# A change to a kernel

A Trainium2 kernel in raw Bass. Each change is traced through the code before it is run; then its result is given, and at the end why.

## The inputs

From the reference program:

~~~python
D_MODEL = 1024
BATCH = 1
SEQ = 1024
DEPTH = 1
MEM_LEN = 256
HEAD_DIM = 64
SWA_HEADS = 8
SWA_KV_HEADS = 2
WINDOW = 128
BLOCK = 128
N_BUCKETS = 32
MAX_DISTANCE = 128
GLA_HEADS = 4
GLA_DK = 32
GLA_DV = 64
GLA_RANK = 16
GLA_TAU = 16.0
GLA_CHUNK = 32
MEM_HEADS = 4
D_FF = 2816
EPS = 1e-6
SWA_Q_W = SWA_HEADS * HEAD_DIM
SWA_KV_W = SWA_KV_HEADS * HEAD_DIM
GLA_QK_W = GLA_HEADS * GLA_DK
GLA_V_W = GLA_HEADS * GLA_DV
MEM_Q_W = MEM_HEADS * HEAD_DIM
MIX_W = SWA_Q_W + GLA_V_W + MEM_Q_W
IN_SIZES = (SWA_Q_W, SWA_KV_W, SWA_KV_W, GLA_QK_W, GLA_QK_W, GLA_V_W, GLA_V_W, GLA_RANK, MEM_Q_W)
IN_W = SWA_Q_W + 2 * SWA_KV_W + 2 * GLA_QK_W + 2 * GLA_V_W + GLA_RANK + MEM_Q_W
kernel_name = "hymba_swa_sink_gla_memxattn_macaron"
_drawn_inputs = setup_inputs
def setup_inputs(seed: int = 0) -> dict:
    key = jax.random.key(seed)
    ks = jax.random.split(key, 24)
    L, D = DEPTH, D_MODEL
    return {
        "x": _normal(ks[0], (BATCH, SEQ, D), 1.0),
        "mem": _normal(ks[1], (BATCH, MEM_LEN, D), 1.0),
        "ffn1_norm": _gain(ks[2], (L, D)),
        "ffn1_w_gate": _normal(ks[3], (L, D, D_FF), D ** -0.5),
        "ffn1_w_up": _normal(ks[4], (L, D, D_FF), D ** -0.5),
        "ffn1_w_down": _normal(ks[5], (L, D_FF, D), D_FF ** -0.5),
        "mix_norm": _gain(ks[6], (L, D)),
        "mem_norm": _gain(ks[7], (L, D)),
        "w_in": _normal(ks[8], (L, D, IN_W), D ** -0.5),
        "w_mem_kv": _normal(ks[9], (L, D, 2 * MEM_Q_W), D ** -0.5),
        "swa_q_norm": _gain(ks[10], (L, HEAD_DIM)),
        "swa_k_norm": _gain(ks[11], (L, HEAD_DIM)),
        "swa_sinks": _normal(ks[12], (L, SWA_HEADS), 0.5),
        "rel_bias": _normal(ks[13], (N_BUCKETS, SWA_HEADS), 0.2),
        "gla_w_gate_up": _normal(ks[14], (L, GLA_RANK, GLA_QK_W), GLA_RANK ** -0.5),
        "gla_b_gate": _normal(ks[15], (L, GLA_QK_W), 0.01),
        "gla_out_norm": _gain(ks[16], (L, GLA_DV)),
        "mem_q_norm": _gain(ks[17], (L, HEAD_DIM)),
        "mem_k_norm": _gain(ks[18], (L, HEAD_DIM)),
        "w_out": _normal(ks[19], (L, MIX_W, D), MIX_W ** -0.5),
        "ffn2_norm": _gain(ks[20], (L, D)),
        "ffn2_w_gate": _normal(ks[21], (L, D, D_FF), D ** -0.5),
        "ffn2_w_up": _normal(ks[22], (L, D, D_FF), D ** -0.5),
        "ffn2_w_down": _normal(ks[23], (L, D_FF, D), D_FF ** -0.5),
    }
def setup_inputs(seed=0):
    import zlib
    import numpy as np
    out = dict(_drawn_inputs(seed))
    spreads = {}
    factors = {'mem_norm': 8.0,
     'swa_q_norm': 8.0,
     'swa_k_norm': 8.0,
     'swa_sinks': 64.0,
     'rel_bias': 13.095,
     'gla_b_gate': 43.909,
     'gla_out_norm': 11.306,
     'mem_q_norm': 8.0,
     'mem_k_norm': 8.0,
     'ffn2_norm': 3.103}
    for name, (base, spread) in spreads.items():
        noise = np.random.default_rng([zlib.crc32(name.encode()), seed]).standard_normal(out[name].shape)
        drawn = base * np.exp(spread * noise) if base else spread * noise
        out[name] = __import__('jax').numpy.asarray(drawn.astype(out[name].dtype))
    for name, factor in factors.items():
        out[name] = (out[name] * factor).astype(out[name].dtype)
    return out
~~~

## The kernel

This version passes the check below. Parts that the changes do not touch are left out, as marked.

~~~python
from contextlib import ExitStack
import itertools
import numpy as np
import concourse.bass as bass
from concourse import mybir
F32 = mybir.dt.float32
F32R = mybir.dt.float32r
U8 = mybir.dt.uint8
ALU = mybir.AluOpType
ACT = mybir.ActivationFunctionType
AX = mybir.AxisListType
P = 128
D = 1024
T = 1024
KT = D // P
HALF = 512
# ... lines 17 to 20 left out
KB = 1024
EPS = 1e-6
MEM = 256
NB = T // P
HEAD = 64
SWA_HEADS = 8
# ... lines 27 to 44 left out
PROJ = ["v", "gv0", "gv1", "glr", "gk", "gq", "mv0", "mv1", "mk0", "mk1", "k",
# ... lines 46 to 50 left out
def build(nc, x_in, mem_in, w_gate1, w_up1, w_down1, w_proj, w_mem, w_out, w_gate2, w_up2, w_down2, gains_in,
# ... lines 52 to 54 left out
    with ctx:
        sb = lambda name, shape, dt=F32: ctx.enter_context(nc.sbuf_tensor(name, shape, dt))
        sem = lambda name: ctx.enter_context(nc.semaphore(name))
# ... lines 58 to 64 left out
        eps = sb("eps", [P, 1])
        gains = sb("gains", [P, 3, KT])
        mem_gain = sb("mem_gain", [P, KT])
        head_gains = sb("head_gains", [P, 5])
# ... lines 69 to 141 left out
        bias, Pg0 = place(184 * KB, ("bias", [P, SWA_HEADS, 2 * P], F32), ("Pg0", [P, 4, 2 * P], F32))
        P_of = [Pg0[:], Pg1[:], rstd[:].rearrange("p (h k) -> p h k", h=4)]
        PT = (glu, PT1, glu)
        ps = ctx.enter_context(nc.psum_tensor("ps", [P, 8, HALF], F32))
        BANK_X, BANK_Y, BANK_BIAS, BANK_WARM, BANK_NORM = (0, 2), (1, 3), 4, 5, 6
        WARM = 10
        DOWN_X, DOWN_Y = 4, 0
        NPROJ = len(PROJ)
# ... lines 150 to 157 left out
        p_ready = sem("p_ready")
        (tok_summed, proj_ready, proj_taken, mem_hi_ready, mem_lo_ready, mem_split, mem_summed, mem_rooted, mem_normed, gate_ready,
         gate_biased, gate_min, gate_log, gate_summed, pool_product, diag_summed, diag_taken, head_squared, head_summed,
         head_rooted, head_normed, out_gate_tanh, out_gate_ready, out_added, gla_gated, gla_hi_ready, gla_lo_ready, state_cleared,
         head_inverted) = [sem(n) for n in (
# ... lines 163 to 166 left out
        scored, probs_ready, inverted, scaled, turned, pt_ready, values_done, shifted, sums_ready = [sem(n) for n in (
# ... lines 168 to 300 left out
        def split_hi(act, f, r, j):
# ... lines 302 to 307 left out
            nc.scalar.activation(part_hi_of(f, r, j), part_source(f, r, j), ACT.Copy).then_inc(part_hi, 1)
# ... lines 309 to 320 left out
        def head_op_hi(act, f, u):
# ... lines 322 to 325 left out
            nc.scalar.activation(unit_slot(u)[:, 0, :], w_of(x, q), ACT.Copy).then_inc(op_hi, 1)
# ... lines 327 to 374 left out
        def head_gated(dve, f, h, a, at, out_):
# ... lines 376 to 381 left out
            nc.vector.tensor_tensor(out_[:], ps[:, pair_bank(h, a, 1), :], at[:], ALU.mult).then_inc(acted, 1)
# ... lines 383 to 404 left out
        def split_op_hi(act, f, i, e):
# ... lines 406 to 413 left out
            nc.scalar.activation(ring[:, e % RING, 0, :], op_source(e), ACT.Copy).then_inc(op_hi, 1)
# ... lines 415 to 457 left out
        def ffn_tensor(pe, f):
            b = Base(f)
            def body(i, first, last):
                n = b.pair + i
                for pos, (name, r) in enumerate(PRODUCTS):
                    for x in range(2):
# ... lines 464 to 481 left out
                        bank = (BANK_X if name in ("P1", "P6", "P7", "P4") else BANK_Y)[x]
# ... lines 483 to 510 left out
        def ffn_scalar(act, f):
            b = Base(f)
            def copy_x(i, x, done, dst, free):
# ... lines 514 to 518 left out
                nc.scalar.activation(dst[:], ps[:, BANK_X[x], :], ACT.Copy).then_inc(copied, 1)
# ... lines 520 to 595 left out
        def ffn_vector(dve, f):
# ... lines 597 to 602 left out
            def gated(i, out_, u, g, n_added, n_silu, name, n_t):
# ... lines 604 to 610 left out
                nc.vector.tensor_tensor(out_[:], u, g[:], ALU.mult).then_inc(acted, 1)
# ... lines 612 to 727 left out
        def down_op_hi(act, f, k):
# ... lines 729 to 736 left out
            nc.scalar.activation(down_ring[:, down_slot(k), 0, :], down_source(f, k), ACT.Copy).then_inc(op_hi, 1)
# ... lines 738 to 760 left out
        EVICTS = {"P1": (0, 0, 0, DOWN_X), "P2": (4, 0, 0, DOWN_Y), "P6": (8, 0, 1, DOWN_X), "P7": (12, 1, 1, DOWN_X),
                  "P4": (20, 1, 0, DOWN_X), "P3": (24, 0, 1, DOWN_Y)}
        AT_ONCE = 4
        LATER = {0: EVICTS["P1"], 1: EVICTS["P2"], 2: EVICTS["P6"], AT_ONCE: (16, 1, 1, DOWN_Y)}
# ... lines 765 to 767 left out
        def down_add(dve, f, p, n, mh, h, bank, j):
# ... lines 769 to 779 left out
            nc.vector.scalar_tensor_tensor(out=dst, in0=ps[:, bank + j, :], scalar=0.5, in1=dst,
                                           op0=ALU.mult, op1=ALU.add).then_inc(down_added, 1)
        def down_tensor(pe, f):
            b = Base(f)
            for p, (name, r) in enumerate(DOWN_PRODUCTS):
                bank = DOWN_X if name in ("P1", "P6", "P7", "P4") else DOWN_Y
# ... lines 786 to 816 left out
        def down_vector(dve, f):
# ... lines 818 to 820 left out
            for q in range(DOWN_STEPS):
# ... lines 822 to 827 left out
                if name in ("P4", "P3") and q % PAIRS == PAIRS - 1:
                    n, mh, h, bank = EVICTS[name]
# ... lines 830 to 833 left out
                if q == (AT_ONCE + 1) * PAIRS - 2:
                    n, mh, h, bank = EVICTS["P7"]
# ... lines 836 to 841 left out
                if p in LATER and j < 4:
                    n, mh, h, bank = LATER[p]
# ... lines 844 to 939 left out
        def norm_root(act, n, halves=range(NHALF)):
            for h in halves:
                bank = ps[:, BANK_NORM + h, :]
                act.wait_ge(norm_summed, NHALF * n + h + 1)
                nc.scalar.activation(bank, bank, ACT.Sqrt, bias=eps[:, 0:1], scale=1.0 / D).then_inc(norm_rooted, 1)
# ... lines 945 to 989 left out
        def norm_pool(pool, n):
            started = set()
            for m, h in square_steps(n):
# ... lines 993 to 999 left out
                if h not in started:
                    started.add(h)
                    nc.gpsimd.tensor_scalar(acc, glu[:, c % 2, :], 1.0, 1.0, ALU.mult, ALU.mult).then_inc(sumsq_added, 1)
# ... lines 1003 to 1005 left out
        def unit_sync(sp, u):
            wait(sp, p_ready, u - 2)
            n = PROJ[u] if u < NPROJ else None
            if n is None:
                src = w_out[(u - NPROJ) * P:(u - NPROJ + 1) * P, :]
            elif n in MEM_UNITS:
# ... lines 1012 to 1019 left out
        def unit_scalar(act, u):
            s = u % 3
            act.wait_ge(p_landed[s], 16 * (u // 3 + 1))
            if u < 3:
                act.wait_ge(masks_ready, SPLITS)
                act.wait_ge(spans_stored, 16)
            if u == NPROJ:
                act.wait_ge(span_summed, NB)
            if u == NPROJ + 1:
                act.wait_ge(turned, unit_count(1, NB - 1))
            if u == NPROJ + 2:
                act.wait_ge(values_done, unit_count(1, NB - 1))
            wait(act, proj_ready, unit_free(u))
            nc.scalar.activation(p_hi[:, s, :], p_raw[:, s, :], ACT.Copy).then_inc(p_hi_ready, 1)
        RANK_UNIT = PROJ.index("glr")
        RANK_AT = 4
        def rank_weights(dve):
            s = RANK_UNIT % 3
            dve.wait_ge(p_landed[s], 16 * (RANK_UNIT // 3 + 1))
            nc.vector.tensor_tensor(w_rank[:], p_raw[:, s, :].rearrange("p (k c) -> p k c", c=P)[:, :, 0:RANK_ROWS],
                                    gains[:, 1, :].unsqueeze(2).to_broadcast([P, KT, RANK_ROWS]), ALU.mult
                                    ).then_inc(p_ready, 1)
        def unit_vector(dve, u, engine=None):
            s = u % 3
            dve.wait_ge(p_hi_ready, u + 1 - (u > RANK_UNIT))
            if u == NPROJ:
                dve.wait_ge(k_gated, NB)
                dve.wait_ge(edge_ready, NB)
            if NPROJ < u < NPROJ + 3:
                dve.wait_ge(o_ready, NB)
            (engine or nc.vector).tensor_tensor(p_lo[:, s, :], p_raw[:, s, :], p_hi[:, s, :].bitcast(F32),
                                    ALU.subtract).then_inc(p_ready, 1)
        groups = [("v", t) for t in range(NB)]
        for n in PROJ[3:]:
            if n == "mv0":
                groups += [("mv", 0), ("mv", 1)]
            elif n == "mv1":
                pass
            elif n in ("mk0", "mk1"):
# ... lines 1059 to 1063 left out
        def units_of(name):
            return {"v": [0, 1, 2], "mv": [6, 7]}.get(name) or [PROJ.index(name)]
# ... lines 1066 to 1073 left out
        for m in range(KT):
            last_group[NPROJ + m] = NG + max(out_count(2 * m), out_count(2 * m + 1))
        normed = [("mk0", 0), ("mk1", 0)] + [(n, h) for n in ("k", "q0", "q1", "q2", "q3", "mq0", "mq1")
                                             for h in range(NHALF)]
        def normed_at(i):
            n, h = normed[i]
            cols = slice(h * HALF, (h + 1) * HALF)
            if n[:2] == "mk":
                return mkT[:, int(n[2]), :], head_gains[:, 3:4]
            if n[:2] == "mq":
                return mqT[:, int(n[2]), cols], head_gains[:, 2:3]
            if n[0] == "q":
                return qT[:, int(n[1]), cols], head_gains[:, 0:1]
            return kT[:, cols], head_gains[:, 1:2]
        def width(i):
            return MEM if normed[i][0][:2] == "mk" else HALF
        GLA_OUT = len(normed)
# ... lines 1091 to 1097 stand in the diff
                nc.scalar.activation(square_hi[:, i % 2, 0:w], src, ACT.Square).then_inc(head_squared, 1)
            nc.scalar.activation(head_buffer(i, w), src, ACT.Square).then_inc(head_squared, 1)
        def squared_count(i):
            return 2 + i + min(i + 1, GLA_OUT)
        def head_square_lo(pool, i, w):
            pool.wait_ge(head_squared, squared_count(i))
            nc.gpsimd.tensor_tensor(square_lo[:, i % 2, 0:w], head_buffer(i, w), square_hi[:, i % 2, 0:w].bitcast(F32),
                                    ALU.subtract).then_inc(pool_product, 1)
        def head_sum(pe, i, w):
            if i >= GLA_OUT:
                pe.wait_ge(head_squared, squared_count(i))
                nc.tensor.matmul(head_bank(i, w), head_ones[:, :].bitcast(F32), head_buffer(i, w), start=True,
                                 stop=True).then_inc(head_summed, 1)
                return
            wait(pe, head_normed, i - 1)
            pe.wait_ge(head_squared, squared_count(i))
            nc.tensor.matmul(head_bank(i, w), head_ones[:, :], square_hi[:, i % 2, 0:w], start=True, stop=False)
            pe.wait_ge(pool_product, i + 2)
            nc.tensor.matmul(head_bank(i, w), head_ones[:, :], square_lo[:, i % 2, 0:w], start=False, stop=True
# ... lines 1117 to 1131 stand in the diff
        def delayed(i):
            if i - DELAY < 0:
                return None
            n, h = groups[i - DELAY]
# ... lines 1136 to 1147 left out
        def proj_tensor(pe):
            for i, (n, h) in enumerate(groups):
                us = units_of(n)
                for u in us:
                    pe.wait_ge(p_ready, u + 1)
# ... lines 1153 to 1157 left out
                if i == NG - 1:
                    spans_of(pe, 0)
                    pe.wait_ge(proj_taken, NG - 2)
                    pe.wait_ge(head_normed, len(normed))
# ... lines 1162 to 1167 left out
                for k in range(0 if n == "glr" else KT):
# ... lines 1169 to 1174 left out
                    elif n == "mv":
# ... lines 1176 to 1178 left out
                    elif n in ("mk0", "mk1"):
# ... lines 1180 to 1188 left out
                if i == 1:
                    pe.wait_ge(sumsq_added, sumsq_count(1))
                    pe.wait_ge(down_added, Base(1).evict)
                    for t in range(NB):
# ... lines 1193 to 1196 left out
                if i == NB - 1:
# ... lines 1198 to 1242 left out
        def proj_scalar(act):
# ... lines 1244 to 1250 left out
            nc.scalar.activation(head_ones[:], head_ones_raw[:], ACT.Copy).then_inc(head_squared, 1)
            for i, (n, h) in enumerate(groups):
# ... lines 1253 to 1261 left out
                if small and small[0] == "gate":
                    g = small[1]
                    bank = ps[:, 4 + g, :]
                    act.wait_ge(gate_min, g + 1)
                    nc.scalar.activation(bank, bank, ACT.Abs).then_inc(gate_log, 1)
                    act.wait_ge(gate_log, 3 * g + 1)
                    nc.scalar.activation(bank, bank, ACT.Exp, scale=-1.0).then_inc(gate_log, 1)
                    act.wait_ge(gate_log, 3 * g + 2)
                    nc.scalar.activation(bank, bank, ACT.Ln, bias=ones[:, 0:1]).then_inc(gate_log, 1)
# ... lines 1271 to 1278 left out
        def proj_vector(dve):
            mem_split_vector(dve)
            dve.wait_ge(mem_rooted, 1)
            nc.vector.reciprocal(rstd_tok[:, 0:KT], ps[:, 5, 0:KT]).then_inc(mem_normed, 1)
            dve.wait_ge(mem_normed, 1)
            for i, (n, h) in enumerate(groups):
                if i == 3:
                    norm_recip(dve, 1)
                if i == NB:
                    dve.wait_ge(mem_rooted, 3)
                    nc.vector.reciprocal(rstd_tok[:, KT:KT + 2], ps[:, 5, KT:KT + 2]).then_inc(mem_normed, 1)
                    nc.vector.reciprocal(memT[:, 0, :], ps[:, 4, 0:MEM]).then_inc(mem_normed, 1)
                    dve.wait_ge(mem_normed, 3)
                for u in prefetch.get(i, []):
                    unit_vector(dve, u)
# ... lines 1294 to 1302 left out
                bank = ps[:, proj_bank(i), :]
                cols = slice(h * HALF, (h + 1) * HALF)
                if n == "v":
                    ins = nc.vector.tensor_scalar(vg[:, h, :], bank[:, 0:3 * P], rstd_tok[:, h:h + 1], None, ALU.mult)
                elif n == "mv":
                    ins = nc.vector.tensor_scalar(mv[:, h, :], bank[:, 0:2 * P], rstd_tok[:, KT + h:KT + h + 1], None,
                                                  ALU.mult)
                elif n in ("mk0", "mk1"):
                    ins = nc.vector.tensor_tensor(mkT[:, int(n[2]), :], bank[:, 0:MEM], memT[:, 0, :], ALU.mult)
                elif n == "gq":
                    ins = nc.vector.scalar_tensor_tensor(out=gqk[:, 0, cols], in0=bank, scalar=float(GLA_DK) ** -0.5,
                                                         in1=rstd[:, cols], op0=ALU.mult, op1=ALU.mult)
                elif n == "glr":
                    ins = nc.vector.tensor_tensor(glu[:, h, :], bank, rstd[:, cols], ALU.mult)
                else:
# ... lines 1318 to 1321 left out
                    ins = nc.vector.tensor_tensor(dst, bank, rstd[:, cols], ALU.mult)
# ... lines 1323 to 1336 left out
                elif small:
                    at, gain = normed_at(small[1])
                    head_norm(dve, small[1], at, gain, width(small[1]))
                if i == gi[("q0", 0)]:
                    dve.wait_ge(diag_summed, 1)
                    nc.vector.tensor_copy(diag_of[:].rearrange("p t h -> p (t h)"), ps[:, 6, 0:NB * GLA_HEADS]
                                          ).then_inc(diag_taken, 1)
        prefetch = {}
        for u in range(RANK_UNIT + 1, NPROJ):
# ... lines 1346 to 1349 left out
            return slice(P, 2 * P) if n == 0 else slice(0, 2 * P)
        def key_tiles(n, u):
            return (1,) if n == 0 and u < 2 else (0, 1)
# ... lines 1353 to 1358 stand in the diff
            return 3 * n + u + 1
        def probs_count(u, n):
            return 14 * n + min(5 * u + 5, 14)
# ... lines 1362 to 1367 left out
        def scores(pe, u, n):
            if u == 0:
                wait(pe, probs_ready, probs_count(2, n - 1))
            elif n:
# ... lines 1372 to 1380 left out
        def spans_of(pe, n):
            wait(pe, pt_ready, unit_count(0, n - 1))
# ... lines 1383 to 1389 left out
        def bias_max(dve, u, n):
            dve.wait_ge(scored, unit_count(u, n))
            wait(dve, turned, unit_count(u, n - 1))
            for i in range(4):
                c = 4 * u + i
                s = ps[:, score_bank(u, n) + i // 2, (i % 2) * 2 * P + band(n).start:(i % 2 + 1) * 2 * P]
                nc.vector.tensor_tensor_reduce(out=P_of[u][:, i, band(n)], in0=s, in1=bias[:, swa_head(c), band(n)], scale=1.0,
# ... lines 1397 to 1400 left out
            nc.vector.tensor_scalar(shift[:, hs], row_max[:, hs], -1.0, None, ALU.mult).then_inc(shifted, 1)
# ... lines 1402 to 1405 left out
        def gate_edges(dve, n):
# ... lines 1407 to 1409 left out
            nc.vector.tensor_tensor(edges[:, n % 2, :, :], decays[:, SPLITS:SPLITS + 2, :], gqk[:, :, blk(n)], ALU.mult
                                    ).then_inc(edge_ready, 1)
        def denominators(dve, u, n):
            hs = slice(4 * u, 4 * u + 4)
            dve.wait_ge(probs_ready, probs_count(u, n))
# ... lines 1415 to 1417 left out
            nc.vector.reciprocal(row_inv[:, hs], row_sum[:, hs]).then_inc(inverted, 1)
        def mix_tensor(pe):
# ... lines 1420 to 1427 left out
            def levels(n):
                pe.wait_ge(q_gated, n + 1)
                pe.wait_ge(k_gated, n + 1)
                wait(pe, pt_ready, unit_count(2, n - 1))
# ... lines 1432 to 1439 left out
                        mm = nc.tensor.matmul(to, kg_of(n)[r, l, :], upper(qg[n % 2][r, l, :], l), start=True, stop=True)
                mm.then_inc(level_ready, 1)
            def turn(u, n):
# ... lines 1443 to 1455 stand in the diff
                pe.wait_ge(edge_ready, n + 1)
                pe.wait_ge(level_taken, SPLITS * (n + 1))
                nc.tensor.transpose(ps[:, VALUE_BANK, 0:P], edges[:, n % 2, 1, :], ident[:, :]).then_inc(k_hat_turned, 1)
# ... lines 1459 to 1465 left out
            def gla_out(n):
                pe.wait_ge(level_taken, SPLITS * (n + 1))
                pe.wait_ge(edge_ready, n + 1)
                wait(pe, state_spread, n)
                for h in range(GLA_HEADS):
                    o = ps[h % 2 * GLA_DV:(h % 2 + 1) * GLA_DV, O_BANK, (h // 2) * P:(h // 2 + 1) * P]
                    mm = nc.tensor.matmul(o, vg[:, n, P + h * GLA_DV:P + (h + 1) * GLA_DV], A_T[n % 2][:, h, :],
                                          start=True, stop=n == 0)
                    if n:
                        mm = nc.tensor.matmul(o, state_heads[:, h, :], edges[:, n % 2, 0, :], start=False, stop=True)
                mm.then_inc(o_ready, 1)
            def values(u, n):
                pe.wait_ge(pt_ready, unit_count(u, n))
                if n < NB - 1:
                    pe.wait_ge(state_ready, n + 1)
                tiles = key_tiles(n, u)
                for kt in tiles:
                    for g in range(2):
                        r = slice(g * HEAD, (g + 1) * HEAD)
                        mm = nc.tensor.matmul(ps[r, VALUE_BANK, u * 2 * P:(u + 1) * 2 * P], vg[:, n - 1 + kt, r],
                                              PT[u][:, kt, g * 2 * P:(g + 1) * 2 * P], start=kt == tiles[0], stop=kt == 1)
                mm.then_inc(values_done, 1)
            def mem_values(n):
                pe.wait_ge(pt_ready, unit_count(2, n))
                pe.wait_ge(o_copied, n + 1)
                for t in range(2):
                    for kt in range(2):
                        for a in range(2):
                            r = slice(a * HEAD, (a + 1) * HEAD)
                            at = 2 * P + t * P
                            mm = nc.tensor.matmul(ps[r, O_BANK, at:at + P], mv[:, kt, (2 * t + a) * HEAD:(2 * t + a + 1) * HEAD],
                                                  PT[2][:, kt, (2 * a + t) * P:(2 * a + t + 1) * P],
                                                  start=kt == 0, stop=kt == 1)
                mm.then_inc(values_done, 1)
            for n in range(NB):
                more = n + 1 < NB
# ... lines 1502 to 1505 left out
                levels(n)
                turn(0, n)
                if more:
# ... lines 1509 to 1528 stand in the diff
        FIRST_SQUARE_AT = (NB - 4, NB - 3)
        def mix_scalar(act):
            def gate_decays(n):
# ... lines 1532 to 1536 left out
                nc.scalar.activation(total, ps[:, SPAN_BANK + 1, HALF - 1:HALF], ACT.Copy, scale=1.0 / GLA_TAU
# ... lines 1538 to 1543 left out
                nc.scalar.activation(decays[:, SPLITS + 1, :], ps[:, SPAN_BANK + 1, 3 * P:4 * P], ACT.Exp, bias=total,
                                     scale=-1.0 / GLA_TAU).then_inc(decay_ready, 1)
            def exps(u, n):
                act.wait_ge(shifted, 5 * n + 2 * u + 1)
                for i in range(4):
                    p, c = P_of[u][:, i, band(n)], 4 * u + i
                    nc.scalar.activation(p, p, ACT.Exp, bias=shift[:, c:c + 1], accum_out=row_sum[:, c:c + 1]
                                         ).then_inc(probs_ready, 1)
                act.wait_ge(shifted, 5 * n + 2 * u + 2)
                nc.scalar.activation(sink_exp[:, 4 * u:4 * u + 4], sink_shift[:, 4 * u:4 * u + 4], ACT.Exp
                                     ).then_inc(probs_ready, 1)
            def mem_exps(n):
                act.wait_ge(shifted, 5 * n + 5)
                wait(act, turned, unit_count(2, n - 1))
                for i in range(4):
                    c = 8 + i
                    nc.scalar.activation(P_of[2][:, i, :], ps[:, SCORE_BANK[2] + i // 2, (i % 2) * MEM:(i % 2 + 1) * MEM],
                                         ACT.Exp, bias=shift[:, c:c + 1], accum_out=row_sum[:, c:c + 1]
                                         ).then_inc(probs_ready, 1)
            def pt_copy(u, n):
                act.wait_ge(turned, unit_count(u, n))
                if u == 0:
                    wait(act, values_done, unit_count(2, n - 1))
                elif u == 1:
                    wait(act, values_done, unit_count(1, n - 1))
                else:
# ... lines 1570 to 1577 stand in the diff
                nc.scalar.activation(k_hat_tok[:], ps[:, VALUE_BANK, 0:P], ACT.Copy).then_inc(k_hat_copied, 1)
            def o_copy(n):
                act.wait_ge(o_ready, n + 1)
                nc.scalar.activation(gqk[:, :, blk(n)], ps[:, O_BANK, 0:2 * P].rearrange("p (j t) -> p j t", j=2), ACT.Copy
                                     ).then_inc(o_copied, 1)
            def out_gate(n):
                wait(act, out_gate_ready, n)
                nc.scalar.activation(tanh_of[:], ggT[:, :, blk(n)], ACT.Tanh, scale=0.5).then_inc(out_gate_tanh, 1)
            def first_square(c):
                act.wait_ge(o_copied, NB // 2)
                act.wait_ge(scored, unit_count(1, NB // 2 - 1))
                head_square(act, GLA_OUT + c, gla_item(c)[2], HALF)
            def swa_hi(n):
                act.wait_ge(values_done, unit_count(1, n))
                nc.scalar.activation(hT_hi[:, 0:4, blk(n)], ps[:, VALUE_BANK, :].rearrange("p (j t) -> p j t", j=4), ACT.Copy
                                     ).then_inc(swa_hi_ready, 1)
            def mem_hi(n):
                act.wait_ge(values_done, unit_count(2, n))
                nc.scalar.activation(hT_hi[:, 6:8, blk(n)], ps[:, O_BANK, 2 * P:4 * P].rearrange("p (j t) -> p j t", j=2),
                                     ACT.Copy).then_inc(mem_y_hi_ready, 1)
            gate_decays(0)
            exps(0, 0)
            for n in range(NB):
# ... lines 1601 to 1616 stand in the diff
                    out_gate(n)
                pt_copy(2, n)
                swa_hi(n)
                if n in FIRST_SQUARE_AT:
                    first_square(FIRST_SQUARE_AT.index(n))
                mem_hi(n)
        def mix_vector(dve):
            def mem_max(n):
                dve.wait_ge(scored, unit_count(2, n))
                wait(dve, probs_ready, probs_count(2, n - 1))
                nc.vector.tensor_reduce(shift[:, 8:12], ps[:, SCORE_BANK[2]:SCORE_BANK[2] + 2, :].rearrange(
                    "p a (b k) -> p (a b) k", k=MEM), AX.X, ALU.max, negate=True).then_inc(shifted, 1)
            def mem_denominators(n):
                dve.wait_ge(probs_ready, probs_count(2, n))
                wait(dve, scaled, scaled_count(2, n - 1))
                nc.vector.reciprocal(row_inv[:, 8:12], row_sum[:, 8:12]).then_inc(inverted, 1)
            def gate_q(n):
                dve.wait_ge(decay_ready, 4 * n + 2)
                wait(dve, level_ready, n - 1)
                nc.vector.tensor_tensor(qg[n % 2][:], decays[:, 0:SPLITS, :],
                                        gqk[:, 0, blk(n)].unsqueeze(1).to_broadcast([P, SPLITS, P]), ALU.mult
                                        ).then_inc(q_gated, 1)
            def take_levels(n):
                dve.wait_ge(level_ready, n + 1)
                dve.wait_ge(diag_set, n + 1)
                for l in range(SPLITS):
# ... lines 1643 to 1645 left out
                    mask = masks[:, l, :].rearrange("p (a c) -> p a c", c=c).unsqueeze(1).to_broadcast([P, GLA_HEADS, a, c])
                    got = ps[:, LEVEL_BANK:LEVEL_BANK + GLA_HEADS, l * HEAD:(l + 1) * HEAD].rearrange(
                        "p h (a c) -> p h a c", c=c)
# ... lines 1649 to 1654 stand in the diff
                if n == 0:
                    dve.wait_ge(state_cleared, 1)
                dve.wait_ge(decay_ready, 4 * n + 3)
                nc.vector.scalar_tensor_tensor(out=state[:], in0=state[:], scalar=chunk_decay[:, n:n + 1],
                                               in1=ps[:, VALUE_BANK, P:P + GLA_DV], op0=ALU.mult, op1=ALU.add
                                               ).then_inc(state_ready, 1)
            def gate_out(n):
                dve.wait_ge(out_gate_tanh, n + 1)
                nc.vector.scalar_tensor_tensor(out=ggT[:, :, blk(n)], in0=tanh_of[:], scalar=1.0, in1=ggT[:, :, blk(n)],
                                               op0=ALU.add, op1=ALU.mult).then_inc(out_gate_ready, 1)
# ... lines 1665 to 1675 left out
            for n in range(NB):
                more = n + 1 < NB
                if n:
                    gate_edges(dve, n)
                if not more:
                    gate_out(n - 1)
                denominators(dve, 1, n)
# ... lines 1683 to 1699 stand in the diff
                    denominators(dve, 0, n + 1)
                    mem_max(n + 1)
        def mix_pool(pool):
            def set_diagonal(n):
                wait(pool, o_ready, n - 1)
                nc.gpsimd.tensor_tensor(A_T[n % 2][:], ident[:].unsqueeze(1).to_broadcast([P, GLA_HEADS, P]),
                                        diag_of[:, n, :].unsqueeze(2).to_broadcast([P, GLA_HEADS, P]), ALU.mult
                                        ).then_inc(diag_set, 1)
            def gate_k(n):
                pool.wait_ge(decay_ready, 4 * n + 2)
                wait(pool, level_ready, n - 1)
                nc.gpsimd.tensor_tensor(kg_of(n)[:], decays[:, 0:SPLITS, :],
                                        gqk[:, 1, blk(n)].unsqueeze(1).to_broadcast([P, SPLITS, P]), ALU.mult
                                        ).then_inc(k_gated, 1)
            def scale(u, n):
                pool.wait_ge(inverted, unit_count(u, n))
                at = band(n) if u < 2 else slice(0, MEM)
                for i in range(4):
                    p = P_of[u][:, i, at]
                    nc.gpsimd.tensor_scalar(p, p, row_inv[:, 4 * u + i:4 * u + i + 1], 1.0, ALU.mult, ALU.mult
                                            ).then_inc(scaled, 1)
            def spread_state(n):
                pool.wait_ge(state_ready, n + 1)
                pool.wait_ge(o_ready, n + 1)
                nc.gpsimd.tensor_tensor(state_heads[:], state[:].unsqueeze(1).to_broadcast([P, GLA_HEADS, GLA_DV]),
                                        head_of[:].unsqueeze(2).to_broadcast([P, GLA_HEADS, GLA_DV]), ALU.mult
# ... lines 1726 to 1733 left out
            for n in range(NB):
# ... lines 1735 to 1740 left out
                if n + 1 < NB:
# ... lines 1742 to 1746 left out
            return j, cols, gqk[:, j, cols]
        def gla_hi(act, c):
            j, cols, at = gla_item(c)
# ... lines 1750 to 1757 stand in the diff
        def gla_lo(dve, c):
            j, cols, at = gla_item(c)
            dve.wait_ge(gla_hi_ready, c + 1)
# ... lines 1761 to 1764 left out
        def out_tensor(pe):
            def product(g, tiles):
                m, h = g // 2, g % 2
                s = (NPROJ + m) % 3
                cols = slice(h * HALF, (h + 1) * HALF)
                pe.wait_ge(p_ready, NPROJ + m + 1)
                for k in tiles:
                    if k == 0:
                        pe.wait_ge(swa_lo_ready, NB // 2 * (h + 1))
                    if k == 6:
                        pe.wait_ge(mem_y_lo_ready, NB // 2 * (h + 1))
# ... lines 1776 to 1778 left out
                    mm = split_product(nc, ps[:, out_bank(g), :], p_hi[:, s, kc], p_lo[:, s, kc],
                                       hT_hi[:, k, cols], hT_lo[:, k, cols], k == 0, k == 5)
                if k == 5:
# ... lines 1782 to 1789 stand in the diff
                    head_sum(pe, GLA_OUT + 2, HALF)
                    head_sum(pe, GLA_OUT + 3, HALF)
            for g in (0, 2, 1, 3):
# ... lines 1793 to 1801 left out
        def out_scalar(act):
            square = lambda c: head_square(act, GLA_OUT + c, gla_item(c)[2], HALF)
            root = lambda c: head_root(act, GLA_OUT + c, HALF)
            unit_scalar(act, NPROJ + 1)
            act.wait_ge(o_copied, NB)
# ... lines 1807 to 1811 left out
            unit_scalar(act, NPROJ + 2)
# ... lines 1813 to 1815 left out
            for i, (m, h) in enumerate(square_steps(2)):
                if h == 0 and m + 3 < KT:
                    unit_scalar(act, NPROJ + m + 3)
# ... lines 1819 to 1826 left out
                        split_hi(act, 1, "B11", j)
                if i == OUT_NORM + 1:
                    for u in range(2, 4):
# ... lines 1830 to 1836 stand in the diff
            gla_lo(dve, 1)
# ... lines 1838 to 1843 stand in the diff
                if i == OUT_NORM:
                    for u in range(2):
                        head_op_lo(dve, 1, u)
# ... lines 1847 to 1859 left out
                done = [u for u in range(NPROJ + 3, NPROJ + KT) if last_group[u - 3] == NG + i + 1]
                for u in done:
                    unit_vector(dve, u)
# ... lines 1863 to 1879 left out
        def _(sp):
# ... lines 1881 to 1893 left out
            for u in range(3, NPROJ):
                unit_sync(sp, u)
            sp.wait_ge(p_ready, NPROJ)
            sp.wait_ge(bias_stored, 16)
            skewed = bias_dram.rearrange("(h x) -> h x", h=SWA_HEADS)[:, P - 1:P - 1 + P * (ROW - 1)]
            sp.dma_start(bias[:], skewed.rearrange("h (p u) -> p h u", u=ROW - 1)[:, :, 0:2 * P]).then_inc(bias_landed, 16)
            sp.wait_ge(proj_ready, last_group[PROJ.index("mq1")])
            sp.dma_start(spans[:], spans_dram).then_inc(spans_landed, 16)
            sp.wait_ge(biased, 8 * NB)
            unit_sync(sp, NPROJ)
            sp.wait_ge(turned, unit_count(0, NB - 1))
            unit_sync(sp, NPROJ + 1)
            unit_sync(sp, NPROJ + 2)
            sp.wait_ge(swa_lo_ready, NB)
            sp.wait_ge(mem_y_lo_ready, NB)
            for u in range(NPROJ + 3, NPROJ + KT):
                unit_sync(sp, u)
                if u == NPROJ + 5:
# ... lines 1912 to 1916 left out
            sp.wait_ge(p_ready, NPROJ + KT)
# ... lines 1918 to 1924 left out
        def _(pool):
            nc.gpsimd.memset(eps[:], EPS).then_inc(const_set, 1)
# ... lines 1927 to 1935 left out
            mem_fold(pool)
            pool.wait_ge(proj_taken, gi[("gq", 1)] + 1)
            nc.gpsimd.tensor_tensor(ggT[:, 0, :], gqk[:, 0, :], gqk[:, 1, :], ALU.mult).then_inc(pool_product, 1)
# ... lines 1939 to 1944 stand in the diff
        @block.scalar
        def _(act):
            act.dma_start(gains[:], gains_in).then_inc(gains_landed, 16)
# ... lines 1948 to 1950 left out
            nc.scalar.activation(rstd_tok[:, 0:1], eps[:], ACT.Sqrt)
# ... lines 1952 to 1986 left out
        def _(dve):
# ... lines 1988 to 2017 left out
            for c, by in ((0, float(HEAD) ** -0.5), (2, float(HEAD) ** -0.5), (4, 0.5)):
                nc.vector.tensor_scalar(head_gains[:, c:c + 1], head_gains[:, c:c + 1], by, None,
                                        ALU.mult).then_inc(gains_scaled, 1)
# ... lines 2021 to 2078 left out
    at = {"q": 0, "k": 512, "v": 640, "gq": 768, "gk": 896, "gv": 1024, "gg": 1280, "glr": 1536, "mq": 1552}
# ... lines 2080 to 2122 left out
~~~

## The check

Each version is built for the chip and then run in the instruction-level simulator with its race detector on. The run must end, and the outputs must be finite and agree with the reference within bounds. A version can fail by a data race, a semaphore race, a deadlock, NaN or inf, wrong values, a read of memory that it has not written, or a refusal by the build. The simulator fills memory that was never written with NaN and refuses most reads of bytes that still belong to an earlier tile.

## Change 1, to the kernel above

~~~diff
--- before.py
+++ after.py
@@ -1091,7 +1091,9 @@
         def head_buffer(i, w):
             return {GLA_OUT: qT[:, 0, 0:w], GLA_OUT + 1: qT[:, 1, 0:w]}.get(i, glu[:, i % 2, 0:w])
         def head_bank(i, w):
-            return ps[:, {GLA_OUT: 0, GLA_OUT + 1: 1}.get(i, 4 + i % 2), 0:w]
+            return ps[:, {GLA_OUT: 6, GLA_OUT + 1: 7}.get(i, 4 + i % 2), 0:w]
+        def root_of(i, w):
+            return head_buffer(i, w) if i in (GLA_OUT, GLA_OUT + 1) else head_bank(i, w)
         def head_square(act, i, src, w):
             wait(act, head_summed, i - 1)
             if i < GLA_OUT:
@@ -1117,15 +1119,18 @@
                              ).then_inc(head_summed, 1)
         def head_root(act, i, w):
             act.wait_ge(head_summed, i + 1)
-            nc.scalar.activation(head_bank(i, w), head_bank(i, w), ACT.Sqrt, bias=eps[:, 0:1],
+            nc.scalar.activation(root_of(i, w), head_bank(i, w), ACT.Sqrt, bias=eps[:, 0:1],
                                  scale=1.0 / HEAD).then_inc(head_rooted, 1)
+        def head_invert(dve, i, w):
+            dve.wait_ge(head_rooted, i + 1)
+            nc.vector.reciprocal(root_of(i, w), root_of(i, w)).then_inc(head_inverted, 1)
+        def head_apply(dve, i, at, gain, w):
+            dve.wait_ge(head_inverted, i + 1)
+            nc.vector.scalar_tensor_tensor(out=at, in0=at, scalar=gain, in1=root_of(i, w), op0=ALU.mult, op1=ALU.mult
+                                           ).then_inc(head_normed, 1)
         def head_norm(dve, i, at, gain, w):
-            dve.wait_ge(head_rooted, i + 1)
-            bank = head_bank(i, w)
-            nc.vector.reciprocal(bank, bank).then_inc(head_inverted, 1)
-            dve.wait_ge(head_inverted, i + 1)
-            nc.vector.scalar_tensor_tensor(out=at, in0=at, scalar=gain, in1=bank, op0=ALU.mult, op1=ALU.mult
-                                           ).then_inc(head_normed, 1)
+            head_invert(dve, i, w)
+            head_apply(dve, i, at, gain, w)
         DELAY = 2
         def proj_bank(i):
             return i % 4 if i < NG - 2 else 6 + i - (NG - 2)
@@ -1353,6 +1358,8 @@
         SCORE_BANK = (0, 2, 0)
         TURN_BANK = (2, 4, 4)
         VALUE_BANK, O_BANK, LEVEL_BANK, SPAN_BANK = 6, 7, 4, 2
+        def turn_bank(u, n):
+            return 0 if (u, n) == (1, NB - 1) else TURN_BANK[u]
         def swa_head(c):
             return 4 * (c // 2 % 2) + 2 * (c // 4) + c % 2
         def unit_count(u, n):
@@ -1443,13 +1450,15 @@
                 pe.wait_ge(scaled, scaled_count(u, n))
                 if u == 0:
                     pe.wait_ge(biased, 8 * n + 8)
+                elif u == 1 and n == NB - 1:
+                    pe.wait_ge(probs_ready, probs_count(2, n))
                 elif u == 1:
                     pe.wait_ge(level_taken, SPLITS * (n + 1))
-                else:
+                elif n < NB - 1:
                     pe.wait_ge(pt_ready, unit_count(1, n))
                 for kt in key_tiles(n, u):
                     for i in range(4):
-                        tr = nc.tensor.transpose(ps[:, TURN_BANK[u] + kt, i * P:(i + 1) * P],
+                        tr = nc.tensor.transpose(ps[:, turn_bank(u, n) + kt, i * P:(i + 1) * P],
                                                  P_of[u][:, i, kt * P:(kt + 1) * P], ident[:, :])
                 tr.then_inc(turned, 1)
             def turn_k_hat(n):
@@ -1509,20 +1518,21 @@
                     scores(pe, 0, n + 1)
                     spans_of(pe, n + 1)
                 else:
-                    pe.wait_ge(probs_ready, probs_count(2, n))
                     head_sum(pe, GLA_OUT, HALF)
                     head_sum(pe, GLA_OUT + 1, HALF)
                 turn(1, n)
                 if more:
                     turn_k_hat(n)
-                gla_out(n)
-                if more:
+                    gla_out(n)
                     scores(pe, 1, n + 1)
                     key_values(n)
                     turn(2, n)
                     values(0, n)
                 else:
+                    pe.wait_ge(head_rooted, GLA_OUT + 1)
                     values(0, n)
+                    pe.wait_ge(head_rooted, GLA_OUT + 2)
+                    gla_out(n)
                     turn(2, n)
                 values(1, n)
                 mem_values(n)
@@ -1570,8 +1580,8 @@
                     act.wait_ge(values_done, unit_count(0, n))
                 tiles = key_tiles(n, u)
                 at = slice(tiles[0], 2)
-                nc.scalar.activation(PT[u][:, at, :], ps[:, TURN_BANK[u] + tiles[0]:TURN_BANK[u] + 2, :], ACT.Copy
-                                     ).then_inc(pt_ready, 1)
+                bank = turn_bank(u, n)
+                nc.scalar.activation(PT[u][:, at, :], ps[:, bank + tiles[0]:bank + 2, :], ACT.Copy).then_inc(pt_ready, 1)
             def k_hat_copy(n):
                 act.wait_ge(k_hat_turned, n + 1)
                 wait(act, kv_ready, n)
@@ -1601,16 +1611,18 @@
                 more = n + 1 < NB
                 exps(1, n)
                 mem_exps(n)
+                if not more:
+                    out_gate(n)
                 pt_copy(0, n)
                 if more:
                     gate_decays(n + 1)
                     k_hat_copy(n)
                 else:
-                    unit_scalar(act, NPROJ)
-                    out_gate(n)
                     for c in range(2):
                         head_root(act, GLA_OUT + c, HALF)
                 pt_copy(1, n)
+                if not more:
+                    unit_scalar(act, NPROJ)
                 o_copy(n)
                 if more:
                     exps(0, n + 1)
@@ -1649,6 +1661,8 @@
                     if l:
                         dve.wait_ge(level_taken, SPLITS * n + l)
                     nc.vector.copy_predicated(to, mask, got).then_inc(level_taken, 1)
+                    if n == NB - 1 and l == 2:
+                        mem_denominators(n)
             def update_state(n):
                 dve.wait_ge(kv_ready, n + 1)
                 wait(dve, state_spread, n)
@@ -1683,17 +1697,18 @@
                 take_levels(n)
                 if more:
                     bias_max(dve, 0, n + 1)
-                mem_denominators(n)
                 if more:
+                    mem_denominators(n)
                     if n:
                         gate_out(n - 1)
                     update_state(n)
                     gate_q(n + 1)
                     bias_max(dve, 1, n + 1)
                 else:
+                    gate_out(n)
+                    head_invert(dve, GLA_OUT, HALF)
                     unit_vector(dve, NPROJ)
-                    gate_out(n)
-                    gla_norm(dve, 0)
+                    gla_apply(dve, 0)
                 swa_lo(n)
                 mem_lo(n)
                 if more:
@@ -1750,8 +1765,11 @@
             act.wait_ge(gla_gated, c + 1)
             nc.scalar.activation(hT_hi[:, 4 + j, cols], at, ACT.Copy).then_inc(gla_hi_ready, 1)
         def gla_norm(dve, c):
+            head_invert(dve, GLA_OUT + c, HALF)
+            gla_apply(dve, c)
+        def gla_apply(dve, c):
             j, cols, at = gla_item(c)
-            head_norm(dve, GLA_OUT + c, at, head_gains[:, 4:5], HALF)
+            head_apply(dve, GLA_OUT + c, at, head_gains[:, 4:5], HALF)
             dve.wait_ge(head_normed, GLA_OUT + c + 1)
             dve.wait_ge(out_gate_ready, NB // 2 * (c // 2 + 1))
             nc.vector.tensor_tensor(at, at, ggT[:, j, cols], ALU.mult).then_inc(gla_gated, 1)
@@ -1782,8 +1800,6 @@
                     mm.then_inc(proj_ready, 1)
             attention, linear = (0, 1, 2, 3, 6, 7), (4, 5)
             for g in range(4):
-                if g in (2, 3):
-                    pe.wait_ge(head_normed, GLA_OUT + g - 1)
                 product(g, attention)
                 if g == 0:
                     pe.wait_ge(pt_ready, unit_count(2, NB - 1))
@@ -1830,7 +1846,6 @@
                         head_op_hi(act, 1, u)
         def out_vector(dve):
             dve.wait_ge(mem_y_lo_ready, NB)
-            unit_vector(dve, NPROJ + 1)
             gla_norm(dve, 1)
             gla_lo(dve, 0)
             gla_norm(dve, 2)
@@ -1838,6 +1853,7 @@
             gla_norm(dve, 3)
             gla_lo(dve, 2)
             gla_lo(dve, 3)
+            dve.wait_ge(p_ready, NPROJ + 2)
             unit_vector(dve, NPROJ + 2)
             for i, g in enumerate(OUT_ORDER):
                 m, h = g // 2, g % 2
@@ -1939,6 +1955,7 @@
             for i in range(GLA_OUT):
                 head_square_lo(pool, i, width(i))
             mix_pool(pool)
+            unit_vector(pool, NPROJ + 1, nc.gpsimd)
             norm_pool(pool, 2)
             pool.wait_ge(gla_lo_ready, 4)
             ffn_pool(pool, 1)
~~~

### Trace

1. Hunks in order.
- `head_bank` for GLA_OUT and GLA_OUT+1 moves from banks 0, 1 to 6, 7. New `root_of` returns the SBUF views qT[:,0] and qT[:,1] for those two.
- `head_root` writes `root_of`. `head_norm` splits into `head_invert` and `head_apply`.
- New `turn_bank`: (1, NB-1) uses banks 0 and 1.
- `turn`: u=1 at the last n waits for probs_ready. u=2 at the last n drops its pt_ready wait.
- `mix_tensor`, last n: the probs_ready wait before the head sums goes, head_rooted waits arrive, and `gla_out` moves after `values(0, n)`.
- `pt_copy` reads `turn_bank`.
- `mix_scalar`, last n: `out_gate` moves earlier and `unit_scalar(NPROJ)` moves after `pt_copy(1)`.
- `take_levels`: `mem_denominators` at l == 2 of the last block.
- `mix_vector`, last n: gate_out, head_invert, unit_vector(NPROJ), gla_apply.
- `gla_norm` splits.
- `out_tensor` loses its head_normed waits.
- `out_vector` loses `unit_vector(NPROJ + 1)` and gains a wait for p_ready NPROJ+2. Pool gains `unit_vector(pool, NPROJ + 1, nc.gpsimd)`.

2. Head sums into banks 6 and 7, with NB=8 and n=7. Could they overwrite what `swa_hi(6)`, `mem_hi(6)` and the DVE low parts still read? The removed probs_ready wait used to cover the ScalarE part. PE still runs `turn(0, 7)` first, with `pe.wait_ge(scaled, scaled_count(u, n))`. Pool's scale(0,7) waits for inverted, which comes from `denominators(dve, 0, n + 1)`. That call stands after `swa_lo(6)` and `mem_lo(6)` in the DVE program. The bodies of these two are left out. Their place in the DVE order supplies the DVE part, and their inputs are the high parts that ScalarE writes. On what is printed this closes. The squares themselves were written at n=4 and n=5, and `head_sum` waits for head_squared.

3. The roots go to qT[:,0] and qT[:,1], in SBUF. ScalarE reads PSUM and writes SBUF, which is legal. `head_root` waits for head_summed, so PE has finished reading the square from the same qT. The reciprocal is SBUF to SBUF on VectorE. `head_apply` waits head_inverted GLA_OUT+1 for c=0, and DVE increments once per item in order. The bytes exist before each read.

4. Reuse of banks 6 and 7. `values(0,7)` writes bank 6 after head_rooted GLA_OUT+1, so bank 6 has been read. `gla_out(7)` writes bank 7 after head_rooted GLA_OUT+2. DVE no longer reads those banks for the norm, because it reads qT. Both accesses are ordered.

5. `turn(1,7)` in banks 0 and 1. Memory scores occupied SCORE_BANK[2] = 0 and 1, read by `mem_exps(7)`. The wait for probs_count(2,7) = 98+14 = 112 covers all of its exps. The DVE read in `mem_max(7)` precedes them through shifted. `turn(2,7)` writes 4 and 5. These held levels, and `gla_out(7)` just before waited `level_taken, SPLITS * (n + 1)`. Bank 4/5 no longer holds turn(1), so the dropped pt_ready wait is not needed there. turn(0,7) used banks 2 and 3.

6. Could the last block deadlock?
- DVE inside take_levels waits for probs_ready 112. ScalarE needs shifted from max steps issued before n=7's take_levels, so it can proceed.
- `out_gate(7)` on ScalarE waits for out_gate_ready 7, from `gate_out(6)`, which stands before take_levels.
- `gate_out(7)` then gets its tanh.
- head_invert needs head_root, which follows pt_copy(0,7). That needs turned(0,7), with no later DVE step involved.
- unit_vector(NPROJ) needs p_hi_ready after pt_copy(1,7), whose turn needs scaled(1,7) from denominators(1,7), already issued.
- PE's `gla_out` needs only ScalarE roots and levels.

No cycle appears.

7. p_ready now has increments from two engines at the end. DVE gives number NPROJ+1 in `unit_vector(dve, NPROJ)`, and Pool is meant to give NPROJ+2. PE's `product(0)` has `pe.wait_ge(p_ready, NPROJ + m + 1)` with m=0, so NPROJ+1. Can Pool's increment arrive first? Waits ahead of it:
- `dve.wait_ge(p_hi_ready, u + 1 - (u > RANK_UNIT))`, which is NPROJ+1 for u=NPROJ+1, issued on Pool.
- `o_ready >= NB`.
- Pool's own earlier `mix_pool` work.

The p_hi_ready count comes from ScalarE's unit_scalar(NPROJ+1), which opens `out_scalar` after the mix. It waits for p_landed, for turned(1,7) and for old proj_ready. SP loads that unit after `wait(sp, p_ready, u - 2)` = NPROJ-1 and turned(0,7), so it does not require NPROJ+1 either.

8. Is there an indirect path from DVE's unit NPROJ to Pool?
- ScalarE's last mix steps are o_copy (o_ready), pt_copy(2) (turned and values), swa_hi and mem_hi (values_done).
- PE's gla_out, values and mem_values wait for head_rooted, level_taken, edge_ready, state_spread, pt_ready and o_copied.
- Pool's scale(2,7) waits for inverted, which DVE now gives inside take_levels, before gate_out, head_invert and the unit.

After take_levels the DVE program still has `gate_out(n)`, `head_invert(dve, GLA_OUT, HALF)` and then `unit_vector(dve, NPROJ)`. Nothing that feeds Pool waits for the unit's own increment. The first things that depend on later DVE work are swa_lo_ready and head_normed, and neither is in the chain to unit_scalar(NPROJ+1).

9. Values for a permitted schedule. p_ready stands at NPROJ. ScalarE splits units NPROJ and NPROJ+1. DVE is delayed in gate_out or the reciprocal. Pool subtracts unit NPROJ+1 and raises p_ready to NPROJ+1. PE's wait for NPROJ+1 passes on the wrong increment. p_lo slot NPROJ%3, which PE reads next, is still unwritten for that unit. The following `swa_lo_ready, NB // 2` = 4 was reached blocks earlier, so it does not restore the order for g=0. In the old code both increments sat on the DVE queue.

10. The new `dve.wait_ge(p_ready, NPROJ + 2)` guards only DVE's unit NPROJ+2 against Pool's increment. SP's unit NPROJ+3 stands after swa_lo_ready NB, which follows DVE's unit, so that reader is ordered. The PE wait of step 7 is not. In `out_tensor`, the dropped head_normed waits protected banks 0 and 1, which the norms have left. The definition of `out_bank` is left out.

11. The bank moves close, and no deadlock is found. The open fault is p_ready: Pool's increment for NPROJ+1 and DVE's for NPROJ are unordered, and PE waits for a value that either one can supply. The stale p_lo read is a consequence of the same missing order. The forecast is a semaphore race.

Verdict before the run: it fails with a semaphore race (chance of passing: 13 in 100).

### Result

The version failed with a data race.

~~~text
PsumBankConflict: PSUM bank conflict (core 0): DVE READ(ps) and the earlier PE WRITE(ps) both use PSUM bank 6, partitions 0-31, and nothing orders them: the earlier instruction is PE instruction #4416 and engine DVE is only synchronized with PE instructions through #4407.
Prior Instruction I-11368 :  PE Matmult wait:S[head_squared]>=34 out=[dt.float32@ps_set+3072:[[4096, 128], [1, 512]]] in=[dt.float32@qT_set:[[4096, 128], [1, 512]], dt.float32@head_ones_set:[[128, 128], [1, 128]]] start_tensor_calc=True stop_tensor_calc=True tile_size=(128, 128) tile_position=(0, 0)  update:S[head_summed]++1
Current Instruction I-6227 : DVE CopyPredicated wait:S[diag_set]>=8 out=[dt.float32@A_T1_set+64:[[512, 128], [128, 4], [1, 64]]] in=[dt.uint8@masks_set:[[448, 128], [0, 4], [1, 64]], dt.float32@ps_set+2048:[[4096, 128], [512, 4], [1, 64]]]  update:S[level_taken]++1
~~~

## Trying a fix

The prior instruction is PE's first head sum: `ps_set+3072` is bank 6, `head_squared` at least 34. The current one is DVE's `copy_predicated` at n = 7, `diag_set` at least 8. Its PSUM input starts at 2048, bank 4, and takes four steps of 512, so the levels fill banks 4 to 7. Step 5 placed them only in 4 and 5. The new `GLA_OUT: 6, GLA_OUT + 1: 7` lets both sums overwrite `levels(7)` unread, since `turn(0, 7)` does not wait for `level_taken`. PE must wait for all `SPLITS * (n + 1)` copies before the first sum; one wait covers both banks. Separately, step 9's `p_ready` fault is real: Pool's increment must follow DVE's unit NPROJ, so Pool waits for it.

~~~diff
--- before.py
+++ after.py
@@ -1519,4 +1519,5 @@
                     spans_of(pe, n + 1)
                 else:
+                    pe.wait_ge(level_taken, SPLITS * (n + 1))
                     head_sum(pe, GLA_OUT, HALF)
                     head_sum(pe, GLA_OUT + 1, HALF)
@@ -1956,4 +1957,5 @@
                 head_square_lo(pool, i, width(i))
             mix_pool(pool)
+            pool.wait_ge(p_ready, NPROJ + 1)
             unit_vector(pool, NPROJ + 1, nc.gpsimd)
             norm_pool(pool, 2)
~~~

The last level copy now precedes both sums. It needs `mem_exps(7)` and `diag_set` 8, neither of which depends on those sums, so no cycle appears. Pool's wait puts its increment after all that PE's NPROJ+1 wait counts; DVE's unit NPROJ needs nothing from Pool after `mix_pool`. The remaining risk is left-out placement: the roots now live longer in `qT`, and `p_lo` may share bytes with other tensors. That leaves moderate doubt. Chance of passing: 80 in 100.

The patched version passed the check.

The pass confirms the two patched places together. It does not prove the Pool wait alone, since no run reported a `p_ready` race, and the patched version was not run on a chip. The try calls that race real, but `unit_free` and parts of `mix_pool` are left out, so it is not shown that nothing there orders the two increments. The patch cures the fault: each level copy reads banks 6 and 7, so the sums need all of them. The sums and the copies cannot overlap in these banks. As placed, the wait also holds `turn(1, n)` behind all the level copies, an order that the change had taken away in the last block. With the same wait, both sums could also stand after `turn(1, n)`, which needs only banks 0 and 1.

## Why change 1 failed

The PSUM page of the Trainium skill gives the rule: a TensorE write and a VectorE access to one bank and quadrant must be ordered. Before the change the sums lay in banks 0 and 1, outside the levels, and the `probs_ready` wait protected the memory scores there.

A chip would be harmed when PE gets ahead: the levels are overwritten, and simultaneous access raises `PSUM_COLLISION`.

The trace in hindsight. Step 2 went wrong. It asked only whether banks 6 and 7 still held data for `swa_hi(6)`, `mem_hi(6)` and the DVE low parts. It never asked about the levels of the current block.

Step 5 is true where it says "`turn(2,7)` writes 4 and 5. These held levels", but it does not ask how far the levels reach. It does not say that they lie only there, as the try above puts it. Step 4 checked only the later writers of banks 6 and 7, and step 11's "The bank moves close" is false for the same reason. Step 6's "PE's `gla_out` needs only ScalarE roots and levels" is too narrow, since `gla_out` also waits for `edge_ready` and `state_spread`; the patched run, which has more waits, still ends without a deadlock.

The finding of steps 7 to 9 is a real missing order by the printed lines, but no run reports it. The patched version does not have it, because `pool.wait_ge(p_ready, NPROJ + 1)` now stands before Pool's subtraction. The verdict rested on that possible race because the trace had missed the bank conflict, which comes earlier in the program.

To carry over. When a PSUM result is moved to another bank, list every access that reaches the new bank; where a slice spans several banks, work out its last bank from the slice and not from the constant's name. Then find what orders the moved accesses after each earlier one and before each later one, in the same block as well as in the neighbouring ones.
